# A change to a kernel

A Trainium2 kernel in raw Bass. Each change is traced through the code before it is run; then its result is given, and at the end why.

## The inputs

From the reference program:

~~~python
D_MODEL = 1024
BATCH = 1
SEQ = 1024
DEPTH = 1
DEC_BATCH = 8
DEC_SEQ = 8
PAST_LEN = 1024
PAGE_SIZE = 128
N_BRANCH = 3
BRANCH_W = 512
CONV_W = BRANCH_W
CONV_K = 31
HG_HEADS = 4
HG_DK = 128
HG_DV = 128
HG_CHUNK = 64
ATT_HEADS = 8
ATT_HD = 64
Q_BLOCK = 128
PEER_HEADS = 8
N_KEYS = 128
N_EXPERTS = N_KEYS * N_KEYS
PEER_DK = 256
PEER_TOPK = 16
PEER_BLOCK = 128
FORGET_BIAS_INIT = 3.0
EPS = 1e-6
GATE_FLOOR = 1e-20
MASK_VALUE = -1e30
IN_SIZES = (2 * CONV_W, HG_HEADS * HG_DK, HG_HEADS * HG_DK, HG_HEADS * HG_DV, HG_HEADS * HG_DV,
            ATT_HEADS * ATT_HD, ATT_HEADS * ATT_HD, ATT_HEADS * ATT_HD, ATT_HEADS, N_BRANCH * D_MODEL)
IN_COLS = sum(IN_SIZES)
kernel_name = 'hybrid_conv_hgrn2_fox_peer_step'
~~~

The reference program's inputs, by name, type and shape:

~~~text
x_prompt: float32 [1, 1024, 1024]
x_sample: float32 [8, 8, 1024]
cache_k: float32 [1, 80, 128, 8, 64]
cache_v: float32 [1, 80, 128, 8, 64]
cache_logf: float32 [1, 80, 128, 8]
state_conv: float32 [1, 8, 30, 512]
state_hgrn: float32 [1, 8, 4, 128, 128]
page_table: int32 [8, 8]
norm1_g: float32 [1, 1024]
w_in: float32 [1, 1024, 7688]
conv_dw: float32 [1, 31, 512]
conv_db: float32 [1, 512]
conv_ln_g: float32 [1, 512]
conv_ln_b: float32 [1, 512]
hg_lb_logits: float32 [1, 512]
hg_norm_g: float32 [1, 128]
att_fb: float32 [1, 8]
w_branch: float32 [1, 3, 512, 1024]
w_out: float32 [1, 1024, 1024]
norm2_g: float32 [1, 1024]
peer_wq: float32 [1, 1024, 2048]
peer_keys: float32 [1, 8, 2, 128, 128]
peer_u: float32 [1, 16384, 1024]
peer_v: float32 [1, 16384, 1024]
final_g: float32 [1024]
~~~

## The kernel

This version passes the check below. Parts that the changes do not touch are left out, as marked.

~~~python
from contextlib import ExitStack
import numpy as np
import concourse.bass as bass
from concourse import mybir
F32, I32, U32 = mybir.dt.float32, mybir.dt.int32, mybir.dt.uint32
ALU, ACT, AX = mybir.AluOpType, mybir.ActivationFunctionType, mybir.AxisListType
P = 128
D = 1024
KD = D // P
SEQ, DB, DT = 1024, 8, 8
NS = DB * DT
T = SEQ + NS
NT = 9
# ... lines 14 to 24 left out
def after(n):
    return n + 1
# ... lines 27 to 34 left out
    def __init__(self, nc, ctx, psum=None):
        self.nc, self.ctx, self.psum, self.banks, self.sems, self.start = nc, ctx, psum, 0, [], []
        ctx.callback(self.clear)
    def sb(self, name, shape, dt=F32):
        return self.ctx.enter_context(self.nc.sbuf_tensor(name, shape, dt))
    def bank(self, name, banks=1):
# ... lines 41 to 64 left out
def stage_norm(nc, io, keep):
    with ExitStack() as ctx:
# ... lines 67 to 72 left out
        consts, sumsq, std, recip, scaled, turned, stored = (
# ... lines 74 to 108 left out
        def _(pe):
            pe.wait_ge(consts, after(48))
            for t in range(NT):
                pe.wait_ge(scaled, after(t + 1))
                if t >= 4:
                    pe.wait_ge(stored, after(t - 3))
# ... lines 115 to 117 left out
def stage_hgrn(nc, io, keep):
    with ExitStack() as ctx:
# ... lines 120 to 129 left out
        at = [m.sb(f"h_at{u}", [P, P]) for u in range(2)]
# ... lines 131 to 156 left out
        def _(sp):
            sp.dma_start(reset[:, :], io["c_reset"].partition_broadcast(P)).then_inc(consts, 16)
            sp.dma_start(masks[:, :, :], io["c_levels"]).then_inc(consts, 16)
            sp.dma_start(batch[:, :], io["c_batch"]).then_inc(consts, 16)
            sp.dma_start(lb[:, 0, :], io["hg_lb"]).then_inc(consts, 16)
            sp.dma_start(gain[:, :], io["hg_norm"]).then_inc(consts, 16)
# ... lines 163 to 176 left out
        def _(pe):
            pe.wait_ge(pool_done, after(1))
            with pe.Fori(0, 4) as i:
# ... lines 180 to 198 left out
                def scores(t):
# ... lines 200 to 213 left out
                    pe.transpose(p_turn[0:n, 0:P], ke[:, cols], keep["ident"][:, :]).then_inc(turn, 1)
                scores(0)
                pe.wait_ge(v_ok, after(3 * i + 3))
                for t in range(NT):
                    n = P if t < NT - 1 else NS
                    if t < NT - 1:
# ... lines 220 to 229 left out
                        for c in range(2):
                            pe.wait_ge(st_ok, after(17 * i + 2 * t + c + 1))
                            pe.matmul(p_o[:, c * 64:c * 64 + 64], state[:, (2 * t + c) % 4, :], qe[:, t * P + c * 64:t * P + c * 64 + 64],
                                      start=False, stop=(c == 1), skip_group_check=True).then_inc((s0_used, o_ps)[c], 1)
# ... lines 234 to 253 left out
        def _(act):
            act.wait_ge(consts, after(80))
            with act.Fori(0, 4) as i:
                act.wait_ge(y_ok, after(i))
# ... lines 258 to 273 left out
                for c in range(3):
                    act.wait_ge(v_z, after(3 * i + c + 1))
                    if c < 2:
                        act.activation(v[:, 4 * c:4 * c + 4, :], pz[3 + c][:, :].rearrange("p (a n) -> p a n", a=4), ACT.Copy).then_inc(v_ok, 1)
                    else:
                        act.activation(v[0:NS, 8, :], pz[5][0:NS, 0:P], ACT.Copy).then_inc(v_ok, 1)
# ... lines 280 to 282 left out
                for t in range(NT):
# ... lines 284 to 287 left out
                    act.activation(keT[0:n, t % 2, :], p_turn[0:n, 0:P], ACT.Copy).then_inc(turned, 1)
                    act.wait_ge(o_ps, after(NT * i + t + 1))
                    act.activation(o[:, t * P:t * P + n], p_o[:, 0:n], ACT.Copy).then_inc(o_ok, 1)
# ... lines 291 to 297 left out
        def _(dve):
            lk = Link(dve, link)
            dve.wait_ge(consts, after(80))
# ... lines 301 to 309 left out
            with dve.Fori(0, 4) as i:
                dve.wait_ge(f_ok, after(3 * i + 3))
                dve.tensor_scalar(f[:, :], f[:, :], lb[:, 6, bass.ds(i, 1)], lb[:, 5, bass.ds(i, 1)], ALU.mult, ALU.add).then_inc(tmp_ok, 1)
                dve.wait_ge(tmp_ok, after(2 * i + 1))
                dve.tensor_scalar(lf[:, :], f[:, :], 1e-20, None, ALU.max).then_inc(fm_ok, 1)
                dve.tensor_scalar(k[:, :], f[:, :], -1.0, 1.0, ALU.mult, ALU.add).then_inc(k_ok, 1)
                dve.wait_ge(lf_ok, after(i + 1))
                dve.tensor_tensor_scan(b[:, :], reset[:, :], lf[:, :], 0.0, ALU.mult, ALU.add).then_inc(b_ok, 1)
# ... lines 318 to 342 left out
                def pick(t):
# ... lines 344 to 352 left out
                    dve.tensor_reduce(at[t % 2][0:n, 0:n], picked[0:n, first:, 0:n].rearrange("p l t -> p t l"), AX.X, ALU.add).then_inc(at_ok, 1)
                pick(0)
                for t in range(NT):
                    if t < NT - 1:
                        for c in range(2):
# ... lines 358 to 364 left out
                            dve.scalar_tensor_tensor(state[:, (2 * t + c + 1) % 4, :], state[:, (2 * t + c) % 4, :], decay[:, end:end + 1],
                                                     p_ds[c][:, 0:P], ALU.mult, ALU.add).then_inc(st_ok, 1)
                        pick(t + 1)
                    else:
                        dve.wait_ge(v_ok, after(3 * i + 3))
# ... lines 370 to 389 left out
                last.then_inc(y_ok, 1)
RING = 6
HEADS, TOPK = 8, 16
EXPERTS = HEADS * TOPK
# ... lines 394 to 408 left out
    def wait(self, back=0):
# ... lines 410 to 418 left out
class Plan:
    def __init__(self, g, start, conv, merge, tap, out, query):
        self.g, self.start, self.tap = g, start, tap
        self.tiles = [(j, 3 * g + j, P if 3 * g + j < 8 else NS) for j in range(3)]
# ... lines 423 to 425 left out
        self.units, self.at = [], start
# ... lines 427 to 446 left out
        self.at = max(self.at, self.one("L", 1).slot + 8)
# ... lines 448 to 464 left out
    def add(self, kind, n, step):
# ... lines 466 to 474 left out
        self.tiles = 3 if g < 2 else 2
# ... lines 476 to 500 left out
PLAN0, PLAN1 = Plan(0, START + 20, 10, 8, 20, 5, 4), Plan(1, FOX1.end, 4, 3, 12, 3, 3)
SAMPLE = PLAN1.end + 6
FOX2 = FoxPlan(2, SAMPLE + DB * BATCH + 14, 7, 3)
FOXES, PLANS = (FOX0, FOX1, FOX2), (PLAN0, PLAN1, Plan(2, FOX2.end, 4, 3, 11, 3, 2))
# ... lines 505 to 510 stand in the diff
    first = CHOOSE.get(t, 14)
    return slots_to(max(t - 1, 0)) + first + (at - 14) * (118 - first) // 104
def stage_experts(nc, io, keep):
    with ExitStack() as ctx:
        m = Place(nc, ctx, keep["psum"])
        ident, xT, branch, groups = keep["ident"], keep["xT"], keep["branch"], keep["groups"]
        ring = m.sb("p_ring", [P, RING, 2 * D])
# ... lines 518 to 524 stand in the diff
        pos_f, e_f = m.sb("p_pos_f", [P, HEADS, TOPK]), m.sb("p_e_f", [P, 2, HEADS, TOPK])
        w, idx = m.sb("p_w", [P, 2, EXPERTS]), m.sb("p_idx", [P, 2, EXPERTS], U32)
        wsum, iota = m.sb("p_wsum", [P, HEADS, 1]), m.sb("p_iota", [P, TOPK])
        hid, gl, act_w = m.sb("p_hid", [P, RING]), m.sb("p_gl", [P, RING]), m.sb("p_act_w", [P, RING])
        stat, stat_f = m.sb("t_stat", [P, 3, 2]), m.sb("p_stat_f", [P, 2])
        wst = [m.sb(f"t_w{u}", [P, 12 * P]) for u in range(3)]
        tmp = m.sb("t_tmp", [P, 6 * GW])
        th, qT, s_ev = ([tmp[:, (2 * x + u) * GW:(2 * x + u + 1) * GW] for u in range(2)] for x in range(3))
        tails, taps, ln, mean_w = m.sb("c_tails", [P, 4, HALO]), m.sb("c_taps", [P, 4, CONV_K + 1]), m.sb("c_ln", [P, 2, 4]), m.sb("c_mean_w", [P, P])
        acc = [m.bank(f"p_acc{u}", 2) for u in range(2)]
# ... lines 535 to 537 left out
        scratch = [ring[:, :, :].rearrange("p r n -> p (r n)"), groups[0], groups[1]]
# ... lines 539 to 545 left out
        hT, hx = xT, groups[2][0:NS, 16 * 320:16 * 320 + D].rearrange("p (k n) -> p k n", k=KD)
# ... lines 547 to 556 left out
        lfc, c_all = tmp[0:64, 0:W], tmp[0:64, W:2 * W + NS]
        nmax, rsum, rinv = m.sb("g_nmax", [P, 1]), m.sb("g_rsum", [P, 1]), m.sb("g_rinv", [P, 1])
        sps = m.psum[:, 2048:2048 + W + NS]
        po, pt_new = m.psum[:, 3136:3264], m.psum[:, 3264:3392]
        c_new, q_new, k_new, v_new = keep["c_new"], keep["q_new"], keep["k_new"], keep["v_new"]
        own, other = (slice(0, 64), slice(64, P)), (slice(64, P), slice(0, 64))
        heads, causal, fb = m.sb("f_heads", [P, 2, 8]), m.sb("f_causal", [P, P]), m.sb("f_fb", [P, 1])
        lf_tok = m.sb("f_lf_tok", [P, NT, 8])
        fnmax, frsum, frinv = m.sb("f_nmax", [P, 2]), m.sb("f_rsum", [P, 2]), m.sb("f_rinv", [P, 2])
        w_fox, w_af = [groups[1][:, 3072:4096], groups[1][:, 6144:7168], groups[2][:, 2560:3584]], hbuf
        af = cs = xn[:, :, :].rearrange("p u n -> p (u n)")[:, 0:T]
        e1 = kbias = cand[:, :, :, :].rearrange("p a b c -> p (a b c)")[:, 0:T]
        lf = groups[2][:, 5120:5120 + T]
        def fox_parts(plan):
            g, n, keys = plan.g, plan.full, plan.off + plan.full
# ... lines 572 to 577 left out
            cuts = [flat[:, at + sum(sizes[:x]):at + sum(sizes[:x + 1])] for x in range(13)]
# ... lines 579 to 585 left out
        row_loaded = [m.sem(f"p_row_loaded{n}") for n in range(RING)]
        w_loaded = [m.sem(f"t_w_loaded{u}") for u in range(3)]
        (x_loaded, s_loaded, h_loaded, halo_loaded) = (m.sem("p_" + x + "_loaded") for x in "x s h halo".split())
        xnb_loaded = [m.sem(f"p_xnb_loaded{u}") for u in range(2)]
        k_loaded, v_loaded = [m.sem(f"g_k{u}_loaded") for u in range(2)], m.sem("g_v_loaded")
        lf_loaded = [m.sem(f"g_lf_loaded{n}") for n in range(PAGES)]
# ... lines 592 to 600 stand in the diff
        (mean_set, tanh_ok, glu_ok, c_link, tails_ps, tail_ok, mean_ps, cen_ok, sq_ok, var_ps, std_ok, rec_ok, nrm_ok, sw_ok) = (
            m.sem("c_" + x) for x in "mean_set tanh_ok glu_ok c_link tails_ps tail_ok mean_ps cen_ok sq_ok var_ps std_ok rec_ok nrm_ok sw_ok".split())
        (idx_tmp, lf_ok, zeroed, c_ok, cn_ok, bk_ok, bq0, bq_ok, qr_ok, sc_ps, max_ok, exp_ok, ri_ok, diag_ok, ta_ps, tb_ps, ta_ok, tb_ok, tn_ok,
         pv, o_ok) = (
            m.sem("g_" + x) for x in (
                "idx_tmp lf_ok zeroed c_ok cn_ok bk_ok bq0 bq_ok qr_ok sc_ps max_ok exp_ok ri_ok diag_ok ta_ps tb_ps ta_ok tb_ok tn_ok pv o_ok").split())
        fw_loaded = [m.sem(f"f_w{u}_loaded") for u in range(3)]
        (af_loaded, fk_loaded, fvl_loaded, fc_loaded) = (m.sem("f_" + x + "_loaded") for x in "af k v c".split())
        (f_consts, af_z, af_ok, e1_ok, lf_ok2, cs_ok, kbias_ok, lft, lft_ok, cs_stored, f_stored, fq_z, fk_z, fv_z, fq_ok, fk_ok, fv_ok,
         fkt_ps, fkt_ok, fbq_ok, fs_ps, fmax, fexp, fri, fdiag, fta_ps, ftb_ps, fta_ok, ftb_ok, fpv, fo_ok, new_ok, knew_ok) = (
            m.sem("f_" + x) for x in (
                "consts af_z af_ok e1_ok lf_ok cs_ok kbias_ok lft lft_ok cs_stored stored q_z k_z v_z q_ok k_ok v_ok kt_ps kt_ok bq_ok "
                "s_ps max exp ri diag ta_ps tb_ps ta_ok tb_ok pv o_ok new_ok knew_ok").split())
# ... lines 614 to 618 left out
        def chunk_of(plan, unit):
            return FIRST[plan.g] + sum(2 if x.kind == "C" else 1 for x in plan.filled[:unit.z])
# ... lines 621 to 648 left out
        def released(sp, k):
            g = sum(k >= x for x in BASES[1:])
# ... lines 651 to 679 left out
        def fox_stores(g, i):
            return (0, 30, 50)[g] + (7, 5, 2)[g] * i + (2 if g == 0 and i else 0)
        def fox_sp(sp, plan):
# ... lines 683 to 692 left out
            else:
# ... lines 694 to 698 left out
                sp.wait_ge(f_stored, after(16 * fox_stores(g, 0)))
# ... lines 700 to 703 left out
            for i in range(4):
# ... lines 705 to 723 left out
                if g < 2:
                    for hh in range(2):
                        sp.dma_start(io["kT_scratch"][i * P + hh * 64:i * P + hh * 64 + 64, off:end], kf[hh][own[hh], off:end]).then_inc(f_stored, 16)
                    sp.dma_start(io["v_scratch"].rearrange("(t p) c -> p t c", p=P)[:, 3 * g:3 * g + nt, rows(i)],
                                 vf[:, 3 * g:3 * g + nt, :]).then_inc(f_stored, 16)
                for src, name in ((vf[:, 3 * g:3 * g + nt, :], "new_v"), (kt[:, 0:nt, :], "new_k")):
                    sp.dma_start(io[name + "_prompt"].rearrange("a b (t p) h d -> p (a b t) (h d)", p=P)[:, 3 * g:3 * g + nt, rows(i)],
                                 src).then_inc(f_stored, 16)
                if g == 0:
                    for src, name in ((v_new[:, rows(i)], "new_v"), (k_tok_s[:, rows(i)], "new_k")):
                        sp.dma_start(io[name + "_sample"].rearrange("a b t h d -> (a b t) (h d)")[:, rows(i)], src).then_inc(f_stored, 16)
                if g == 0 and i == 0:
                    sp.wait_ge(lft_ok, after(2))
                    with nc.allow_non_contiguous_dma(reason="8 values per token"):
                        sp.dma_start(io["new_logf_prompt"].rearrange("a b (t p) h -> p (a b t) (h)", p=P), lf_tok[:, 0:8, :]).then_inc(f_stored, 16)
                        sp.dma_start(io["new_logf_sample"].rearrange("a b t h -> (a b t) h"), lf_tok[0:NS, 8, :]).then_inc(f_stored, 16)
# ... lines 740 to 805 left out
        def fox_pe(pe, plan):
# ... lines 807 to 809 left out
            def scores(i, n):
# ... lines 811 to 826 left out
                pe.matmul(wide[:, t * P:(t + 1) * P], ident[:, :], causal[:, :], start=False, stop=True,
                          skip_group_check=True).then_inc(fs_ps, 1)
            def turn(i, n, half):
# ... lines 830 to 840 left out
                last.then_inc((fta_ps, ftb_ps)[half], 1)
# ... lines 842 to 877 left out
        def fox_act(act, plan):
# ... lines 879 to 881 left out
            def turned(i, n, half):
# ... lines 883 to 885 left out
                act.wait_ge((fta_ps, ftb_ps)[half], after((u, plan.long_before(i, n))[half] + 1))
                act.wait_ge(fpv, after(max(u - (1 if plan.twice else 0), 0)))
                end = (t + 1) * P
                if half == 0:
                    act.activation(ptf[x][:, 0:min(end, 512)], pb[2][:, 0:min(end, 512)], ACT.Copy).then_inc(fta_ok, 1)
                else:
                    act.activation(ptf[x][:, 512:end], pb[2][:, 0:end - 512], ACT.Copy).then_inc(ftb_ok, 1)
# ... lines 893 to 901 left out
            if g == 0:
# ... lines 903 to 910 left out
                act.activation(e1[:, :], e1[:, :], ACT.Exp, scale=-1.0).then_inc(e1_ok, 1)
                act.wait_ge(e1_ok, after(2))
                act.activation(e1[:, :], e1[:, :], ACT.Ln, bias=1.0).then_inc(e1_ok, 1)
            for i in range(4):
# ... lines 915 to 917 left out
                if g == 0:
                    act.activation(q_new[:, i, :], pb[0][:, GW:GW + NS], ACT.Copy, scale=0.125).then_inc(new_ok, 1)
# ... lines 920 to 925 left out
                act.wait_ge(f_stored, after(16 * fox_stores(g, i)))
                if g == 0:
                    act.activation(v_new[:, rows(i)], pb[2][0:NS, 3 * P:4 * P], ACT.Copy).then_inc(new_ok, 1)
                act.activation(vf[:, 3 * g:3 * g + nt, :], pb[2][:, 0:full].rearrange("p (t c) -> p t c", t=nt), ACT.Copy).then_inc(fv_ok, 1)
                if g == 0 and i == 0:
                    act.wait_ge(lft, after(1))
                    act.activation(lf_tok[:, 0:8, :], banks[0][3].rearrange("p (t h) -> p t h", t=8)[:, :, 0:8], ACT.Copy).then_inc(lft_ok, 1)
                    act.activation(lf_tok[0:NS, 8, :], banks[0][0][0:NS, 0:8], ACT.Copy).then_inc(lft_ok, 1)
# ... lines 934 to 952 left out
        def fox_dve(dve, plan):
# ... lines 954 to 961 left out
            def shares(i, n):
# ... lines 963 to 968 left out
                dve.tensor_scalar(df[x], ident[:, :], frinv[:, x:x + 1], None, ALU.mult).then_inc(fdiag, 1)
# ... lines 970 to 973 left out
            if g == 0:
# ... lines 975 to 985 left out
                dve.tensor_scalar(kbias[:, :], cs[:, :], row_coef[:, 0:1], row_coef[:, 1:2], ALU.mult, ALU.add).then_inc(kbias_ok, 1)
# ... lines 987 to 990 left out
            for i in range(4):
# ... lines 992 to 1002 left out
                dve.wait_ge(f_stored, after(16 * fox_stores(g, i)))
# ... lines 1004 to 1034 left out
        def trunk_sp(sp, plan):
            g = plan.g
            if g == 2:
                for i in range(2):
                    yield plan.start - 2
                    sp.wait_ge(fo_ok, after(32))
                    sp.wait_ge(f_stored, after(16 * 58))
# ... lines 1042 to 1102 left out
        def units_pe(pe, plan):
            g, n = plan.g, plan.width
            for unit in plan.units:
# ... lines 1106 to 1136 left out
                elif unit.kind == "T":
# ... lines 1138 to 1142 left out
                    pe.transpose(gate[0:NS, P:2 * P], glu_s, ident[:, :]).then_inc(tails_ps, 1)
# ... lines 1144 to 1207 left out
        def units_act(act, plan):
            g, n = plan.g, plan.width
            for unit in plan.units:
                if unit.kind in "CM":
# ... lines 1212 to 1218 left out
                    if unit.kind == "M":
                        act.activation(out, banks[g][unit.gate][:, 0:n], ACT.Tanh, scale=0.5).then_inc(th_ok, 1)
                    else:
                        act.activation(out, banks[g][unit.gate][:, 0:n], ACT.Tanh, scale=0.5).then_inc(tanh_ok, 1)
                        act.wait_ge(tanh_ok, after(4 * g + unit.n + 1))
                        act.activation(out, out, ACT.Copy, scale=0.5, bias=0.5).then_inc(th_ok, 1)
                elif unit.kind == "T":
# ... lines 1226 to 1228 left out
                    act.activation(tail_s[:, unit.n * P:(unit.n + 1) * P], banks[g][unit.gate][0:NS, P:2 * P], ACT.Copy).then_inc(tail_ok, 1)
# ... lines 1230 to 1237 left out
        def swish_act(act, plan):
            g = plan.g
            yield plan.one("L", 1).slot + 6
            if g == 0:
                act.wait_ge(consts, after(16 * CONSTS))
            act.wait_ge(nrm_ok, after(g + 1))
            for i in range(4):
                act.activation(branch[g][:, i, :], branch[g][:, i, :], ACT.Silu, scale=ln[:, 0, i:i + 1], bias=ln[:, 1, i:i + 1]).then_inc(sw_ok, 1)
        def rest_act(act, plan):
            g, n = plan.g, plan.width
            def turned(j, t, nj):
                yield plan.norm + 3 * j + 8
                act.wait_ge(xt_ps, after(3 * g + j + 1))
                act.activation(xnT[g][:, :, j * P:j * P + nj], pairs[g][j % 2].rearrange("p (k n) -> p k n", k=KD)[:, :, 0:nj], ACT.Copy).then_inc(xt_ok, 1)
            for j, t, nj in plan.tiles:
# ... lines 1253 to 1260 left out
                act.activation(stat[0:nj, j, 1:2], stat[0:nj, j, 0:1], ACT.Sqrt, scale=1.0 / D, bias=keep["eps"][0:nj, 0:1]).then_inc(sd_ok, 1)
# ... lines 1262 to 1264 left out
            def s_copy(c):
# ... lines 1266 to 1271 left out
                if first:
                    act.activation(s[:, c, :], banks[g][2 + c % 2][:, 0:P], ACT.Copy).then_inc(s_part, 1)
                if plan.full < GW:
                    act.activation(s_ev[c % 2][0:NS, 2 * P:GW], banks[g][2 + c % 2][0:NS, 2 * P:GW], ACT.Copy).then_inc(s_part, 1)
                act.activation(s_ev[c % 2][:, first:plan.full], banks[g][2 + c % 2][:, first:plan.full], ACT.Copy).then_inc(s_ok, 1)
            for c in range(16):
# ... lines 1278 to 1280 left out
                act.activation(qT[c % 2][:, 0:n], banks[g][c % 2][:, 0:n], ACT.Copy).then_inc(q_ok, 1)
# ... lines 1282 to 1284 left out
        def units_dve(dve, ch, plan):
            g, n = plan.g, plan.width
            for unit in plan.of("M"):
# ... lines 1288 to 1294 left out
                if nb == 1:
                    dve.scalar_tensor_tensor(to, gate, 1.0, value, ALU.add, ALU.mult).then_inc(mg_ok, 1)
                else:
# ... lines 1298 to 1300 left out
                    dve.tensor_tensor(to, to, gate, ALU.add).then_inc(mg_ok, 1)
        def conv_ops(g):
            return (0, 132, 264, 524)[g]
        def conv_dve(dve, ch, plan):
            g, n, full = plan.g, plan.width, plan.full
            for i in range(4):
# ... lines 1307 to 1309 left out
                if i == 0 and g:
                    dve.wait_ge(h_stored, after(16 * 3 * g))
                    dve.wait_ge(f_stored, after(16 * (50, 58)[g - 1]))
# ... lines 1313 to 1334 left out
                if g == 0 and i == 0:
                    dve.wait_ge(consts, after(16 * CONSTS))
# ... lines 1337 to 1358 left out
        def rest_dve(dve, plan):
            g, n = plan.g, plan.width
            for cc in range(8):
# ... lines 1362 to 1365 left out
                if plan.full < GW:
                    to = hx[0:NS, cc, :]
                    dve.scalar_tensor_tensor(to, banks[g][cc % 4][0:NS, 2 * P:GW], 0.5, to, ALU.mult, ALU.add).then_inc(res_part, 1)
                to = hT[g][:, cc, 0:plan.full]
                dve.scalar_tensor_tensor(to, banks[g][cc % 4][:, 0:plan.full], 0.5, to, ALU.mult, ALU.add).then_inc(res_ok, 1)
            for j, t, nj in plan.tiles:
                yield plan.norm + 3 * j + 3
                if g == 0 and j == 0:
                    dve.wait_ge(consts, after(16 * CONSTS))
# ... lines 1375 to 1379 left out
        def choose_sp(sp, t, u):
# ... lines 1381 to 1385 left out
            if t >= 2:
                sp.wait_ge(dot_ok, after(slots_to(t - 1)))
            sp.dma_start(xn[:, u, :], io["xn_scratch"][t * P:(t + 1) * P, :]).then_inc(xnb_loaded[u], 16)
            if t:
                yield choose_at(t, 12)
                if t >= 2:
                    sp.wait_ge(acc_ps, after(t - 1))
                for half in range(2):
                    sp.wait_ge(s_stored[half], after(16 * s_stored_by(g, 16)))
                sp.wait_ge(idx_ok, after(t))
# ... lines 1396 to 1409 left out
            ch.wait()
            ch(dve.max_index(ind[:, 8:16], val[:, 8:16], values))
            yield
        def choose_dve(dve, ch, t, u):
            yield choose_at(t, 14)
            if t:
                dve.wait_ge(s_loaded, 16 * t)
            ch.wait()
            ch(dve.memset(sv[:, :, :], 0.0))
            for c in range(16):
                if t == 0:
                    dve.wait_ge(s_part, after(c + 1))
                for n, _ in enumerate(top16(dve, ch, s[:, c, :], sv[:, c, :], si[:, c, :])):
                    yield choose_at(t, 14 + (5 * c + n + 1) * 50 // 80)
# ... lines 1424 to 1426 left out
            ch(dve.tensor_tensor(cand[:, :, :, :], pairs[:, :, 0, :].unsqueeze(3).broadcast_to(shape),
                                 pairs[:, :, 1, :].unsqueeze(2).broadcast_to(shape), ALU.add))
            yield choose_at(t, 66)
            for hd in range(HEADS):
                for n, _ in enumerate(top16(dve, ch, cand[:, hd, :, :].rearrange("p a b -> p (a b)"), top[:, hd, :], pos[:, hd, :])):
                    yield choose_at(t, 66 + (5 * hd + n + 1) * 24 // 40)
            for half in range(2):
                yield choose_at(t, 91 + 8 * half)
                ch.wait()
                if half == 0:
# ... lines 1437 to 1442 left out
                yield choose_at(t, 93 + 8 * half)
# ... lines 1444 to 1446 left out
                yield choose_at(t, 95 + 8 * half)
                of_half = si_f[:, :, :].rearrange("p (h s) k -> p h s k", s=2)[:, :, half, :]
                ch.wait()
                ch(dve.tensor_tensor(cand[:, :, :, :], cand[:, :, :, :], of_half.unsqueeze(2).broadcast_to(shape), ALU.mult))
                yield choose_at(t, 97 + 8 * half)
                ch.wait()
                ch(dve.tensor_reduce(e_f[:, half, :, :], cand[:, :, :, :], AX.X, ALU.add))
            yield choose_at(t, 107)
            ch.wait()
            ch(dve.scalar_tensor_tensor(e_f[:, 0, :, :], e_f[:, 0, :, :], float(P), e_f[:, 1, :, :], ALU.mult, ALU.add))
            ch.wait()
            dve.tensor_copy(idx[:, u, :].rearrange("p (h k) -> p h k", h=HEADS), e_f[:, 0, :, :]).then_inc(idx_ok, 1)
            wv = w[:, u, :].rearrange("p (h k) -> p h k", h=HEADS)
            dve.tensor_tensor(wv, top[:, :, :], top[:, :, 0:1].broadcast_to([P, HEADS, TOPK]), ALU.subtract).then_inc(wd_ok, 1)
            yield choose_at(t, 113)
            dve.wait_ge(we_ok, after(t + 1))
            dve.tensor_reduce(wsum[:, :, :], wv, AX.X, ALU.add).then_inc(w_ok, 1)
            dve.wait_ge(w_ok, after(3 * t + 1))
            dve.reciprocal(wsum[:, :, :], wsum[:, :, :]).then_inc(w_ok, 1)
            dve.wait_ge(w_ok, after(3 * t + 2))
            dve.tensor_tensor(wv, wv, wsum[:, :, :].broadcast_to([P, HEADS, TOPK]), ALU.mult).then_inc(w_ok, 1)
            if t == 8:
                dve.wait_ge(idx_ok, after(t + 1))
                dve.wait_ge(w_ok, after(3 * t + 3))
                for x in (idx, w):
                    dve.tensor_copy(x[NS:P, u, 0:EXPERTS // 2], x[NS:P, u, EXPERTS // 2:EXPERTS]).then_inc(halved, 1)
        def choose_act(act, t, u):
            yield choose_at(t, 110)
            act.wait_ge(wd_ok, after(t + 1))
            act.activation(w[:, u, :], w[:, u, :], ACT.Exp).then_inc(we_ok, 1)
        def finish_sp(sp, t, u, n):
            base = slots_to(t + 1)
# ... lines 1479 to 1486 stand in the diff
            sp.dma_start(y, hbuf[0:n, :]).then_inc(stored, 16)
# ... lines 1488 to 1494 stand in the diff
            act.activation(hbuf[0:n, :], acc[u][0:n, :], ACT.Square, accum_out=stat_f[0:n, 0:1]).then_inc(fss, 1)
            act.wait_ge(fss, after(t + 1))
            act.activation(stat_f[0:n, 1:2], stat_f[0:n, 0:1], ACT.Sqrt, scale=1.0 / D, bias=keep["eps"][0:n, 0:1]).then_inc(fsd, 1)
        def finish_pe(pe, t, u, n):
            yield slots_to(t + 1) + 7
# ... lines 1500 to 1507 stand in the diff
                                     start=False, stop=(k % 4 == 3 and part == P // n - 1), is_transpose=True, skip_group_check=True)
            last.then_inc(acc_ps, 1)
        def finish_dve(dve, t, u, n):
            yield slots_to(t + 1) + 13
            dve.wait_ge(fsd, after(t + 1))
            dve.reciprocal(stat_f[0:n, 1:2], stat_f[0:n, 1:2]).then_inc(frs, 1)
            dve.wait_ge(frs, after(t + 1))
            dve.scalar_tensor_tensor(hbuf[0:n, :], acc[u][0:n, :], stat_f[0:n, 1:2], gain_f[0:n, :], ALU.mult, ALU.mult).then_inc(y_ok, 1)
# ... lines 1516 to 1552 left out
        def sample_pe(pe):
            for b in range(DB):
# ... lines 1555 to 1579 left out
                for half in range(2):
                    yield at + 12 + half
                    pe.wait_ge(diag_ok, after(b + 1))
                    pe.wait_ge(*((tb_ok, after(b)), (ta_ok, after(b + 1)))[half])
# ... lines 1584 to 1588 left out
                    last.then_inc((ta_ps, tb_ps)[half], 1)
# ... lines 1590 to 1605 left out
        def sample_act(act):
            for b in range(DB):
# ... lines 1608 to 1613 left out
                for half in range(2):
                    yield at + 13 + half
                    act.wait_ge((ta_ps, tb_ps)[half], after(b + 1))
                    act.wait_ge(pv, after(b))
                    act.activation(pT[:, 4 * half:4 * half + 4, :], pb[3].rearrange("p (n r) -> p n r", n=4), ACT.Copy).then_inc((ta_ok, tb_ok)[half], 1)
                act.activation(pT[0:NS, 8, :], pt_new[0:NS, :], ACT.Copy).then_inc(tn_ok, 1)
        def sample_dve(dve):
            for b in range(DB):
# ... lines 1622 to 1631 left out
                dve.tensor_scalar(diag, ident[:, :], rinv[:, 0:1], None, ALU.mult).then_inc(diag_ok, 1)
# ... lines 1633 to 1640 left out
        def prepare(dve, b):
# ... lines 1642 to 1652 left out
            dve.tensor_tensor_scan(c_all[:, 0:W], ones[0:64, 0:1].broadcast_to([64, W]), lfc, 0.0, ALU.mult, ALU.add).then_inc(c_ok, 1)
            dve.wait_ge(c_ok, after(b + 1))
            dve.tensor_scalar(c_all[:, W:W + NS], c_new[:, :], c_all[:, W - 1:W], None, ALU.add).then_inc(cn_ok, 1)
# ... lines 1656 to 1661 left out
            dve.tensor_tensor(bias_q, bias_q, sel[:, 0, :], ALU.add).then_inc(bk_ok, 1)
            yield at
            dve.wait_ge(bk_ok, after(b + 1))
            dve.tensor_scalar(c_all, c_all, row_coef[0:64, 0:1], row_coef[0:64, 1:2], ALU.mult, ALU.add).then_inc(bq_ok, 1)
# ... lines 1666 to 1668 left out
        def _(sp):
            first = [Pace(fox_sp(sp, FOX0)), Pace(trunk_sp(sp, PLANS[0]))]
            for dst, src in ((gain2, "norm2_g"), (gain_f, "final_g"), (pages, "page_table")):
                sp.dma_start(dst[:, :], io[src].partition_broadcast(P)).then_inc(consts, 16)
            for dst, src in ((iota, "c_iota16"), (taps, "conv_taps"), (ln, "conv_ln"), (lane, "c_lane"), (sel, "c_sel"), (mask_new, "c_mask")):
                sp.dma_start(dst[:], io[src]).then_inc(consts, 16)
# ... lines 1675 to 1678 left out
            Pace(choose_sp(sp, 0, 0)).to(EXPERTS)
            trunk = [Pace(fox_sp(sp, FOX1)), Pace(trunk_sp(sp, PLANS[1])), Pace(sample_sp(sp)), Pace(fox_sp(sp, FOX2)), Pace(trunk_sp(sp, PLANS[2]))]
            ends = []
            for t, u, n, slots in tiles():
                work = trunk + ends + ([Pace(choose_sp(sp, t + 1, 1 - u))] if t < 8 else [])
                for c in range(slots):
                    for x in work:
                        x.to(slots_to(t) + c)
                ends = [Pace(finish_sp(sp, t, u, n))]
            ends[0].to(slots_to(9) + EXPERTS)
            sp.wait_ge(stored, after(16 * TILES))
            sp.wait_ge(tails_stored, after(16 * (2 + DB)))
            sp.wait_ge(f_stored, after(16 * 58))
        @block.gpsimd
        def _(pool):
# ... lines 1694 to 1699 left out
            for t, u, n, slots in tiles():
                if t < 8:
                    pool.wait_ge(idx_ok, after(t + 1))
                else:
                    pool.wait_ge(halved, after(2))
# ... lines 1705 to 1711 stand in the diff
        @block.tensor
        def _(pe):
            first = [Pace(fox_project(pe, FOX0)), Pace(fox_pe(pe, FOX0)), Pace(units_pe(pe, PLANS[0])), Pace(rest_pe(pe, PLANS[0]))]
            for at in range(START, 0):
# ... lines 1716 to 1718 left out
                     Pace(fox_project(pe, FOX2)), Pace(fox_pe(pe, FOX2)), Pace(units_pe(pe, PLANS[2])), Pace(rest_pe(pe, PLANS[2]))]
            ends = []
            for t, u, n, slots in tiles():
                if t >= 2:
# ... lines 1723 to 1734 stand in the diff
            ends[0].to(slots_to(9) + EXPERTS)
        @block.scalar
        def _(act):
            first = [Pace(fox_act(act, FOX0)), Pace(units_act(act, PLANS[0])), Pace(swish_act(act, PLANS[0])), Pace(rest_act(act, PLANS[0]))]
# ... lines 1739 to 1741 left out
            Pace(choose_act(act, 0, 0)).to(EXPERTS)
# ... lines 1743 to 1745 left out
            for t, u, n, slots in tiles():
                if t < 8:
                    act.wait_ge(w_ok, after(3 * t + 3))
                else:
                    act.wait_ge(halved, after(2))
                work = ends + trunk + ([Pace(choose_act(act, t + 1, 1 - u))] if t < 8 else [])
                for c in range(slots):
                    at = slots_to(t) + c
                    g = at % RING
                    act.wait_ge(dot_ok, after(at + 1))
# ... lines 1756 to 1764 stand in the diff
            ends[0].to(slots_to(9) + EXPERTS)
        @block.vector
        def _(dve):
            ch, t_ch, c_ch, g_ch = Chain(dve, link), Chain(dve, t_link), Chain(dve, c_link), Chain(dve, idx_tmp)
            first = [Pace(fox_dve(dve, FOX0)), Pace(units_dve(dve, t_ch, PLANS[0])), Pace(conv_dve(dve, c_ch, PLANS[0])), Pace(rest_dve(dve, PLANS[0]))]
            for at in range(START, 0):
                for x in first:
                    x.to(at)
            Pace(choose_dve(dve, ch, 0, 0)).to(EXPERTS)
            dve.wait_ge(zeroed, after(1))
            dve.wait_ge(s_stored[0], after(16 * 8))
            dve.wait_ge(s_stored[1], after(16 * 8))
            g_ch(dve.tensor_copy(pages_f, pages[:, :]))
            g_ch(dve.tensor_copy(lane_f[:, :], lane[:, :]))
            g_ch.wait()
            g_ch(dve.tensor_scalar(idx_f, pages_f, 8.0, lane_f[:, 1:2], ALU.mult, ALU.add))
            g_ch.wait()
# ... lines 1782 to 1786 left out
            for t, u, n, slots in tiles():
                work = ends + trunk + ([Pace(choose_dve(dve, ch, t + 1, 1 - u))] if t < 8 else [])
                dve.wait_ge(xnb_loaded[u], 16 * (t // 2 + 1))
                for c in range(slots):
                    at = slots_to(t) + c
                    g = at % RING
# ... lines 1793 to 1798 stand in the diff
            ends[0].to(slots_to(9) + EXPERTS)
OUTPUTS = (
    ("y_prompt", (1, SEQ, D)), ("y_sample", (DB, DT, D)),
    ("new_k_prompt", (1, 1, SEQ, 8, 64)), ("new_v_prompt", (1, 1, SEQ, 8, 64)), ("new_logf_prompt", (1, 1, SEQ, 8)),
# ... lines 1803 to 1806 left out
def build(nc, io, stages):
    with ExitStack() as ctx:
        m = Place(nc, ctx)
        for name, width in (("h_scratch", D), ("xn_scratch", D), ("s_scratch", 2 * D), ("v_scratch", 512)):
# ... lines 1811 to 1813 left out
        keep = {"ident": m.sb("ident", [P, P]), "eps": m.sb("eps", [P, 1]),
                "psum": ctx.enter_context(nc.psum_tensor("psum", [P, 8 * 512], F32))}
# ... lines 1816 to 1824 left out
def laid_out(inputs):
    a = {k: np.asarray(v) for k, v in inputs.items()}
    w = a["w_in"][0].reshape(KD, P, -1).transpose(1, 0, 2)
    def tiles(starts, width=P):
        return np.concatenate([w[:, :, s:s + width].reshape(P, KD * width) for s in starts])
    out = {}
    out["x_all"] = np.concatenate([a["x_prompt"][0], a["x_sample"].reshape(NS, D), np.zeros((TP - T, D), np.float32)])
# ... lines 1832 to 1837 left out
    wb = a["w_branch"][0].reshape(3, 4, P, D).transpose(0, 2, 1, 3)
    out["w_merge"] = np.concatenate([
        np.concatenate([wb[n][:, :, P * i:P * (i + 1)], w[:, :, 4616 + D * n + P * i:4616 + D * n + P * (i + 1)]], 1)
# ... lines 1841 to 1894 left out
    io = {k: nc.dram_tensor("in_" + k, v.shape, mybir.dt.from_np(v.dtype), kind="ExternalInput").ap() for k, v in arrays.items()}
    for name, shape in OUTPUTS:
        io[name] = nc.dram_tensor("out_" + name, shape, F32, kind="ExternalOutput").ap()
# ... lines 1898 to 1900 left out
~~~

## The check

Each version is built for the chip and then run in the instruction-level simulator with its race detector on. The run must end, and the outputs must be finite and agree with the reference within bounds. A version can fail by a data race, a semaphore race, a deadlock, NaN or inf, wrong values, a read of memory that it has not written, or a refusal by the build. The simulator fills memory that was never written with NaN and refuses most reads of bytes that still belong to an earlier tile.

## Change 1, to the kernel above

~~~diff
--- before.py
+++ after.py
@@ -505,6 +505,10 @@
 CHOOSE = {3: PLAN1.end - 253, 6: PLANS[2].end - 637}
 def tiles():
     return [(t, t % 2, P, EXPERTS) for t in range(8)] + [(8, 0, NS, EXPERTS // 2)]
+def by_dve(c):
+    return c >= 28 and c % 3 == 2
+def summed(at, dve):
+    return sum(by_dve(x % EXPERTS) == dve for x in range(at))
 def slots_to(t):
     return min(t * EXPERTS, 8 * EXPERTS + EXPERTS // 2)
 def choose_at(t, at):
@@ -518,7 +522,7 @@
         xn, cand = m.sb("p_xn", [P, 2, D]), m.sb("p_cand", [P, HEADS, TOPK, TOPK])
         hbuf, gain2, gain_f = m.sb("p_h", [P, D]), m.sb("p_gain2", [P, D]), m.sb("p_gain_f", [P, D])
         s = cand[:, :, :, :].rearrange("p a b c -> p (a b c)").rearrange("p (c n) -> p c n", c=16)
-        yT = s[:, 0:KD, :]
+        yT, h_in, v_sum = s[:, 0:KD, :], s[:, KD:2 * KD, :].rearrange("p c n -> p (c n)"), hbuf
         sv, si = m.sb("p_sv", [P, 16, TOPK]), m.sb("p_si", [P, 16, TOPK], U32)
         si_f = m.sb("p_si_f", [P, 16, TOPK])
         top, pos, pos2 = m.sb("p_top", [P, HEADS, TOPK]), m.sb("p_pos", [P, HEADS, TOPK], U32), m.sb("p_pos2", [P, HEADS, TOPK], U32)
@@ -592,9 +596,9 @@
         h_stored, xn_stored = m.sem("t_h_stored"), [m.sem(f"t_xn_stored{j}") for j in range(3)]
         s_stored = [m.sem(f"t_s_stored{u}") for u in range(2)]
         stored, tails_stored = m.sem("p_stored"), m.sem("c_tails_stored")
-        (consts, halved, row_free, dot_ok, gl_ok, act_ok, v_ok, yT_ok, acc_ps, y_ok, link, idx_ok, wd_ok, we_ok, w_ok, fss, fsd, frs) = (
+        (consts, halved, row_free, part_ok, dot_ok, gl_ok, act_ok, v_ok, yT_ok, acc_ps, y_ok, link, idx_ok, wd_ok, we_ok, w_ok, fss, fsd, frs) = (
             m.sem("p_" + x) for x in (
-                "consts halved row_free dot_ok gl_ok act_ok v_ok yT_ok acc_ps y_ok link idx_ok wd_ok we_ok w_ok fss fsd frs").split())
+                "consts halved row_free part_ok dot_ok gl_ok act_ok v_ok yT_ok acc_ps y_ok link idx_ok wd_ok we_ok w_ok fss fsd frs").split())
         (g_z, v_z, th_ok, mg_ok, o_ps, res_ok, ss_ok, sd_ok, rs_ok, xn_ok, xt_ps, xt_ok, q_ps, q_ok, s_ps, s_part, s_ok, t_link, res_part) = (
             m.sem("t_" + x) for x in (
                 "g_z v_z th_ok mg_ok o_ps res_ok ss_ok sd_ok rs_ok xn_ok xt_ps xt_ok q_ps q_ok s_ps s_part s_ok t_link res_part").split())
@@ -1479,8 +1483,9 @@
             g = t // 3
             yield base + 1
             sp.wait_ge(h_stored, after(16 * (3 * (g + 1) + (g == 2))))
-            sp.wait_ge(stored, after(16 * t))
-            sp.dma_start(hbuf[0:n, :], io["h_scratch"][t * P:t * P + n, :]).then_inc(h_loaded, 16)
+            if t < 8:
+                sp.wait_ge(idx_ok, after(t + 2))
+            sp.dma_start(h_in[0:n, :], io["h_scratch"][t * P:t * P + n, :]).then_inc(h_loaded, 16)
             yield base + 18
             sp.wait_ge(y_ok, after(t + 1))
             y = io["y_prompt"][0, t * P:(t + 1) * P, :] if t < 8 else io["y_sample"].rearrange("b t d -> (b t) d")
@@ -1488,7 +1493,7 @@
         def finish_act(act, t, u, n):
             base = slots_to(t + 1)
             yield base + 4
-            act.wait_ge(row_free, after(slots_to(t + 1)))
+            act.wait_ge(row_free, after(summed(slots_to(t + 1), False)))
             act.activation(yT[:, :, :], acc[u].rearrange("p (k n) -> p k n", k=KD), ACT.Copy).then_inc(yT_ok, 1)
             yield base + 10
             act.wait_ge(acc_ps, after(t + 1))
@@ -1500,8 +1505,13 @@
             pe.wait_ge(h_loaded, 16 * (t + 1))
             pe.wait_ge(yT_ok, after(t + 1))
             for hf in range(2):
-                pe.matmul(acc[u][0:n, hf * 512:(hf + 1) * 512], ident[0:n, 0:n], hbuf[0:n, hf * 512:(hf + 1) * 512],
+                pe.matmul(acc[u][0:n, hf * 512:(hf + 1) * 512], ident[0:n, 0:n], h_in[0:n, hf * 512:(hf + 1) * 512],
                           start=True, stop=False, skip_group_check=True)
+            pe.wait_ge(part_ok, after(summed(slots_to(t + 1), True)))
+            for hf in range(2):
+                for half in range(P // n):
+                    pe.matmul(acc[u][0:n, hf * 512:(hf + 1) * 512], ident[half * n:half * n + n, half * n:half * n + n],
+                              v_sum[half * n:half * n + n, hf * 512:(hf + 1) * 512], start=False, stop=False, skip_group_check=True)
             for k in range(KD):
                 for part in range(P // n):
                     last = pe.matmul(acc[u][0:n, k * P:(k + 1) * P], yT[:, k, part * n:part * n + n], ident[:, :],
@@ -1705,7 +1715,8 @@
                 for c in range(slots):
                     at = slots_to(t) + c
                     if at >= RING:
-                        pool.wait_ge(row_free, after(at - RING + 1))
+                        dve = by_dve((at - RING) % EXPERTS)
+                        pool.wait_ge(part_ok if dve else row_free, after(summed(at - RING + 1, dve)))
                     pool.indirect_dma_start(ring[:, at % RING, :], None, io["peer_uv"],
                                             bass.IndirectOffsetOnAxis(ap=idx[:, u, c:c + 1], axis=0)).then_inc(row_loaded[at % RING], 16)
                     work.to(at)
@@ -1723,12 +1734,13 @@
                     pe.wait_ge(y_ok, after(t - 1))
                 for c in range(slots):
                     at = slots_to(t) + c
-                    pe.wait_ge(v_ok, after(at + 1))
-                    for k in range(KD):
-                        last = pe.matmul(acc[u][:, k * P:(k + 1) * P], ring[:, at % RING, D + k * P:D + (k + 1) * P], ident[:, :],
-                                         start=(c == 0 and k % 4 == 0), stop=(c == slots - 1 and k % 4 == 3), is_transpose=True,
-                                         skip_group_check=True)
-                    last.then_inc(row_free, 1)
+                    if not by_dve(c):
+                        pe.wait_ge(v_ok, after(summed(at + 1, False)))
+                        for k in range(KD):
+                            last = pe.matmul(acc[u][:, k * P:(k + 1) * P], ring[:, at % RING, D + k * P:D + (k + 1) * P], ident[:, :],
+                                             start=(c == 0 and k % 4 == 0), stop=(c == slots - 1 and k % 4 == 3), is_transpose=True,
+                                             skip_group_check=True)
+                        last.then_inc(row_free, 1)
                     for x in ends + trunk:
                         x.to(at)
                 ends = [Pace(finish_pe(pe, t, u, n))]
@@ -1756,9 +1768,10 @@
                     act.activation(gl[:, g:g + 1], hid[:, g:g + 1], ACT.Gelu).then_inc(gl_ok, 1)
                     act.wait_ge(gl_ok, after(at + 1))
                     act.activation(act_w[:, g:g + 1], gl[:, g:g + 1], ACT.Copy, scale=w[:, u, c:c + 1]).then_inc(act_ok, 1)
-                    act.wait_ge(act_ok, after(at + 1))
-                    act.wait_ge(row_loaded[g], 16 * (at // RING + 1))
-                    act.activation(ring[:, g, D:2 * D], ring[:, g, D:2 * D], ACT.Copy, scale=act_w[:, g:g + 1]).then_inc(v_ok, 1)
+                    if not by_dve(c):
+                        act.wait_ge(act_ok, after(at + 1))
+                        act.wait_ge(row_loaded[g], 16 * (at // RING + 1))
+                        act.activation(ring[:, g, D:2 * D], ring[:, g, D:2 * D], ACT.Copy, scale=act_w[:, g:g + 1]).then_inc(v_ok, 1)
                     for x in work:
                         x.to(at)
                 ends = [Pace(finish_act(act, t, u, n))]
@@ -1793,6 +1806,16 @@
                     dve.wait_ge(row_loaded[g], 16 * (at // RING + 1))
                     dve.tensor_tensor_reduce(out=ring[:, g, 0:D], in0=ring[:, g, 0:D], in1=xn[:, u, :], scale=1.0, scalar=0.0,
                                              op0=ALU.mult, op1=ALU.add, accum_out=hid[:, g:g + 1]).then_inc(dot_ok, 1)
+                    if c and by_dve(c - 1):
+                        b = (at - 1) % RING
+                        dve.wait_ge(act_ok, after(at))
+                        dve.wait_ge(part_ok, after(summed(at - 1, True)))
+                        if summed(at - 1, True) == summed(slots_to(t), True):
+                            dve.wait_ge(stored, after(16 * t))
+                            dve.tensor_scalar(v_sum[:, :], ring[:, b, D:2 * D], act_w[:, b:b + 1], None, ALU.mult).then_inc(part_ok, 1)
+                        else:
+                            dve.scalar_tensor_tensor(v_sum[:, :], ring[:, b, D:2 * D], act_w[:, b:b + 1], v_sum[:, :],
+                                                     ALU.mult, ALU.add).then_inc(part_ok, 1)
                     for x in work:
                         x.to(at)
                 ends = [Pace(finish_dve(dve, t, u, n))]
~~~

### Trace

1. The hunks in order.
- Helpers: `by_dve(c)` and `summed(at, dve)`; host arithmetic only.
- Aliases: `h_in` is the upper half of `s` (memory of `cand`); `v_sum` is `hbuf`.
- Semaphore `part_ok` joins the tuple and the name string.
- `finish_sp`: the `stored` wait becomes `idx_ok` for t < 8; the load goes to `h_in`.
- `finish_act`: the `row_free` target is recounted.
- `finish_pe`: reads `h_in`, waits `part_ok`, adds identity matmuls of `v_sum` into `acc[u]`.
- Pool: refill waits on `part_ok` or `row_free`.
- PE and ACT loops: work on `by_dve` slots skipped.
- DVE loop: one slot late, adds the row times `act_w` into `v_sum`.

2. Which slots move? For 128 slots, c = 29, 32, ..., 125: 33 slots. For the last tile's 64 slots, c = 29, ..., 62: 12 slots. The DVE acts at slot c for c-1, so slot 125 is summed at 126 and slot 62 at 63; none is lost at a tile's end. PE's `start` needs c = 0 and its `stop` needs c = 127 or 63; 127 % 3 = 1 and 63 % 3 = 0, so both stay on PE. Tuple and name string both put `part_ok` after `row_free`, so the unpacking lines up.

3. Do the counts match? `v_ok` is incremented only under `if not by_dve(c)`, and PE waits `after(summed(at + 1, False))`. At at = 28 that is 29; at at = 30, slot 29 being skipped, it is 30, which ACT's increment for slot 30 makes. `row_free` rises once per PE slot, 95 per full tile, and `finish_act` waits for `summed(slots_to(t + 1), False)`, which is 95 for tile 0. `part_ok` rises 33 per tile, and `finish_pe` waits 33. In tile 8, x % 128 starts again at 0 because 1024 is a multiple of 128. All agree.

4. Can the pool overwrite a row too soon? Refill at = 35 replaces slot 29: `dve` is true and the wait is `part_ok` for `summed(30, True)` = 1, the increment of the instruction that reads slot 29. Refill 36 waits `row_free` for `summed(31, False)` = 30, through slot 30. Across a tile, at = 128 looks at slot 122, a DVE slot, and `summed(123, True)` includes it. The first half of the row, used by the dot, is covered too: the sum waited `act_ok`, which followed `dot_ok`. Closed.

5. Are `hid`, `gl` and `act_w` safe when their columns are reused after six slots? The path through ACT's `v_ok` is gone for DVE slots. The sum of slot 29 at slot 30 waits `act_ok` `after(30)`, meaning slots 0 to 29. Its own `part_ok` gates the refill of 35, whose `row_loaded` gates dot 35, whose `dot_ok` gates ACT's rewrite of `act_w[:, 5]`. That chain orders both the rewrite of `hid` and that of `act_w`. Closed by the pool's new wait.

6. Is `v_sum` written before it is read, and ordered? For the first sum of a tile, `summed(at - 1, True) == summed(slots_to(t), True)` holds: 0 == 0 at at = 30 in tile 0, and 33 == 33 at at = 158 in tile 1. That branch is `tensor_scalar`, a plain write of all 128 partitions. Each later sum waits `part_ok` for every earlier one, so the read-after-write on the Vector engine has a semaphore, which the Trainium skill's VectorE page says is needed. The operands are fp32 SBUF from partition 0, with a [P, 1] pointer scalar.

7. Who else uses `hbuf`? `finish_act` writes Square into it after `acc_ps`, which comes after PE read `v_sum`. The DVE then writes y after `fsd`, and SP stores it. The next tile's first sum waits `stored` `after(16 * t)`, covering tiles 0 to t-1. `w_af` is also `hbuf`: its lines are left out, but its product goes through ACT's `e1` and the DVE's `kbias` for g == 0, before slot 0. Left-out lines of the trunk might name `hbuf`; no printed line does so later.

8. Is `h_in` free when SP loads it at base + 1? `cand` belongs to the choice for tile t+1, done during tile t. SP waits `idx_ok` `after(t + 2)`. The last read of `cand`, the `tensor_reduce` into `e_f`, precedes that copy through two `ch.wait()`. For the next `s` load, `choose_sp` for t+2 waits `acc_ps` `after(t + 1)`, incremented by PE after its reads of `h_in`. Does t = 8, with no `idx_ok` wait and `stored` removed, race with tile 7's reads? SP has already waited `y_ok` `after(8)` in `finish_sp` for tile 7, which descends from `acc_ps`, and `idx_ok` `after(9)` there as well. Closed. The view is 8 × 128 = 1024 contiguous elements.

9. Is the arithmetic in `finish_pe` right? `acc[u]` is copied to `yT` first. Then `start=True` on each 512-column bank writes h, the identity matmuls add `v_sum`, and the transposes add `yT` back. For n = 64 the second half uses `ident[64:128, 64:128]` with `v_sum[64:128]`: both start at partition 64, a legal row position, and the output starts at 0. Both expert halves are added, as `part` does for `yT`.

10. The two halves in tile 8 are different row tiles writing one bank. The Trainium skill's PSUM page warns that writes from different row tiles into one bank × quadrant collide, with nothing in the ISA to restrict it. Here `half` 0 and `half` 1 are issued consecutively on one queue with no wait. That is a hazard on silicon. The TensorE page states that matmuls complete in program order, and nothing printed shows the simulator reporting two writes of the same engine as a race. It stays open as a risk.

11. Can the closer coupling deadlock? DVE slot `at` now needs ACT through slot at-1, hence ACT's paced work through at-2. A cycle needs ACT work at slot s waiting for DVE work at s+2 or later. The printed pairs run the other way: `wd_ok` 107 then 110, `we_ok` 110 then 113, `fsd` base+10 then base+13. `stored` is needed at slot 30 of the tile and the store is paced at base+18, after y at base+13. SP's new `idx_ok` wait at base+1 names a choice finished by choice position 107 of the preceding tile. PE's `part_ok` wait at base+7 names sums issued by slot 126 of the preceding tile. No printed cycle; the trunk's left-out waits could hide one.

12. Weighing: counts, buffer reuse and sums all close. The riskiest new access is the accumulation in `hbuf`, closed by `dve.wait_ge(stored, after(16 * t))` and PE's `part_ok` wait. What remains is the row-tile pair in tile 8 (a possible B) and left-out uses of `hbuf` or trunk waits (B or D). None is shown to fail, so the forecast is a pass.

Verdict before the run: it passes the check (chance of passing: 77 in 100).

### Result

The version failed with a data race.

~~~text
PsumBankConflict: PSUM bank conflict (core 0): PE WRITE(psum) and the earlier PE WRITE(psum) both use PSUM bank 0, partitions 0-31, and nothing orders them: the earlier instruction is PE instruction #11868 and engine PE is only synchronized with PE instructions through #11865. PSUM collision: two Tensor Engine matmuls from different row tiles (stationary operands at SBUF partitions 0 and 64, tiling mode 64x64) write the same PSUM bank quadrant (partitions 0-63 and 0-63) without ordering. The PE array runs different row tiles of one tiling mode concurrently; on trn2 this is NRT error 1004 (PSUM_COLLISION) at 4 or more fp32 columns per matmul and silently wrong sums at 1-2 columns.
Prior Instruction I-21969 :  PE Matmult wait:S[p_part_ok]>=277 out=[dt.float32@psum_set:[[4096, 64], [1, 512]]] in=[dt.float32@p_h_set:[[1024, 64], [1, 512]], dt.float32@ident_set:[[128, 64], [1, 64]]] start_tensor_calc=False stop_tensor_calc=False tile_size=(64, 64) tile_position=(0, 0) 
Current Instruction I-21970 :  PE Matmult out=[dt.float32@psum_set:[[4096, 64], [1, 512]]] in=[dt.float32@p_h_set+65536:[[1024, 64], [1, 512]], dt.float32@ident_set+8256:[[128, 64], [1, 64]]] start_tensor_calc=False stop_tensor_calc=False tile_size=(64, 64) tile_position=(64, 0) 
~~~

## Trying a fix

Step 10 names it. Instructions I-21969 and I-21970 are tile 8's two `half` matmuls, stationary operands at partitions 0 and 64, both writing bank 0. One row tile must serve both: contract all 128 partitions and let `ident` columns select the half.

~~~diff
--- before.py
+++ after.py
@@ -1511,6 +1511,6 @@
             for hf in range(2):
                 for half in range(P // n):
-                    pe.matmul(acc[u][0:n, hf * 512:(hf + 1) * 512], ident[half * n:half * n + n, half * n:half * n + n],
-                              v_sum[half * n:half * n + n, hf * 512:(hf + 1) * 512], start=False, stop=False, skip_group_check=True)
+                    pe.matmul(acc[u][0:n, hf * 512:(hf + 1) * 512], ident[:, half * n:half * n + n],
+                              v_sum[:, hf * 512:(hf + 1) * 512], start=False, stop=False, skip_group_check=True)
             for k in range(KD):
                 for part in range(P // n):
~~~

Both sums now contract 128 partitions from partition 0, as the following `yT` transposes already do, so no two row tiles meet. Column m of each `ident` slice picks row `half * n + m`, the same sum. The unused rows are multiplied by zero, and every partition of `v_sum` is written, so no NaN enters. Counts and space stay. The message came in the last tile; only its Square, scaling, store and the value comparison remain as risks. Chance of passing: 90 in 100.

The patched version passed the check.

The run confirms that the conflict is gone and the check passes; the patched version was not run on a chip. It cures the fault. "One row tile must serve both" is too strong: a wait on the first half's completion would also order them. "only its Square, scaling, store" omits tile 8's later matmuls and `yT` transposes. No printed line shows another such pair.

## Why change 1 failed

The deciding rule is on the Trainium skill's PSUM page: different row tiles must not write one bank and quadrant at once, and queue order does not separate them. Before the change, the transposes cut `yT` along its free dimension (`part * n`), so both inputs of those transposes spanned all 128 partitions.

A chip would be harmed: the same page measured error 1004 at 4 or more fp32 columns, and these matmuls have 512.

The trace in hindsight. Step 10 found the pair, stated the rule and called it a hazard on silicon, then left it as a risk. It leaned on matmuls completing in program order and on nothing printed showing the simulator reporting such a pair. The TensorE page's own packing section shows row tiles starting about 4 ns apart, so ordered completion does not keep their writes apart. With n = 64 certain for tile 8 and no wait between the halves, the step should have ended in a forecast of failure.

Step 9 holds as arithmetic: partition 64 is a legal row position, and both halves are added, as with `part`. It does not answer step 10, because `part` moves along the free dimension, not to another row tile. The patched version uses that same distinction: it moves `half` to the columns of `ident`.

Step 3's "`part_ok` rises 33 per tile" and step 11's "slot 126 of the preceding tile" hold for full tiles only; tile 8 has 12 sums, the last issued at slot 63. Step 3's "`finish_pe` waits 33" holds for tile 0 only, since the wait is for the running total: the message shows 277 for tile 8, which is `after` of 8 × 33 + 12. Step 1's "work on `by_dve` slots skipped" is too wide for ACT, which still computes `gl` and `act_w` for those slots. Step 12 ranked the accumulation in `hbuf` as the riskiest new access and forecast a pass; the pair of step 10 was the one that failed.

To carry over. When a change adds matmuls that contract over only part of the 128 partitions into one PSUM bank, compare the start partitions of their stationary operands: different row tiles of one tiling mode writing the same PSUM bank and quadrant can collide, and queue order alone does not order them.
